# A change to a kernel

A Trainium2 kernel in Tile for eight cores. Each change is traced through the code before it is run; then its result is given, and at the end why.

## The reference

~~~python
import jax, jax.numpy as jnp
from jax import lax
import numpy as np
D_MODEL = 1024
BATCH = 1
SEQ = 256
DEPTH = 1
POOL_WIDTH = D_MODEL // 2
POOL_WINDOWS = (2, 4, 8, 16)
N_POOL_GROUPS = len(POOL_WINDOWS)
POOL_GROUP = POOL_WIDTH // N_POOL_GROUPS
N_HEADS = 8
HEAD_DIM = 64
ATTN_WIDTH = N_HEADS * HEAD_DIM
MOBA_BLOCK = 256
MOBA_TOPK = 3
Q_CHUNK = 32
D_FF = 4 * D_MODEL
N_BRANCHES = 2
IN_WIDTH = POOL_WIDTH + 3 * ATTN_WIDTH + N_BRANCHES * D_MODEL
EPS = 1e-6
NEG = -1e30
kernel_name = "hybrid_pool_moba_gated_block"
def rmsnorm(x, g):
    xf = x.astype(jnp.float32)
    y = xf * lax.rsqrt(jnp.mean(xf * xf, axis=-1, keepdims=True) + EPS) * g.astype(jnp.float32)
    return y.astype(x.dtype)
def alibi_slopes(n_heads):
    return jnp.asarray(2.0 ** (-8.0 * np.arange(1, n_heads + 1) / n_heads), dtype=jnp.float32)
def pool_mixer(p, pool_w, pool_scale):
    pf = p.astype(jnp.float32)
    B, S, _ = pf.shape
    cs = jnp.concatenate([jnp.zeros_like(pf[:, :1]), jnp.cumsum(pf, axis=1)], axis=1)
    t = jnp.arange(S)
    outs = []
    for g, w in enumerate(POOL_WINDOWS):
        sl = slice(g * POOL_GROUP, (g + 1) * POOL_GROUP)
        lo = jnp.maximum(t + 1 - w, 0)
        win_sum = cs[:, 1:, sl] - cs[:, lo, sl]
        count = jnp.minimum(t + 1, w).astype(jnp.float32)[None, :, None]
        outs.append(win_sum / count - pf[:, :, sl])
    y = jnp.stack(outs, axis=2)
    y = jnp.einsum('bsgc,gcd->bsgd', y, pool_w.astype(jnp.float32))
    y = y.reshape(B, S, POOL_WIDTH) * pool_scale.astype(jnp.float32)
    return y.astype(p.dtype)
def moba_attention(q, k, v):
    B, S, H, Dh = q.shape
    nb = -(-S // MOBA_BLOCK)
    s_pad = nb * MOBA_BLOCK
    qf = q.transpose(0, 2, 1, 3).astype(jnp.float32) * (HEAD_DIM ** -0.5)
    pad = ((0, 0), (0, 0), (0, s_pad - S), (0, 0))
    kf = jnp.pad(k.transpose(0, 2, 1, 3).astype(jnp.float32), pad)
    vf = jnp.pad(v.transpose(0, 2, 1, 3).astype(jnp.float32), pad)
    kb = kf.reshape(B, H, nb, MOBA_BLOCK, Dh)
    vb = vf.reshape(B, H, nb, MOBA_BLOCK, Dh)
    slope = alibi_slopes(H)[None, :, None, None]
    t = jnp.arange(S)
    qblk = t // MOBA_BLOCK
    k_sel = min(MOBA_TOPK, nb - 1)
    if k_sel > 0:
        kmean = jnp.mean(kb, axis=3)
        gate = jnp.einsum('bhsd,bhnd->bhsn', qf, kmean)
        past = jnp.arange(nb)[None, :] < qblk[:, None]
        gate = jnp.where(past[None, None], gate, NEG)
        _, sel = lax.top_k(gate, k_sel)
    else:
        sel = jnp.zeros((B, H, S, 0), dtype=jnp.int32)
    n_chunks = S // Q_CHUNK
    q_c = qf.reshape(B, H, n_chunks, Q_CHUNK, Dh).transpose(2, 0, 1, 3, 4)
    sel_c = sel.reshape(B, H, n_chunks, Q_CHUNK, k_sel).transpose(2, 0, 1, 3, 4)
    bi = jnp.arange(B)[:, None, None]
    hi = jnp.arange(H)[None, :, None]
    kpos_in = jnp.arange(MOBA_BLOCK)
    def chunk_attn(args):
        c, qc, selc = args
        tq = c * Q_CHUNK + jnp.arange(Q_CHUNK)
        own = (c * Q_CHUNK) // MOBA_BLOCK
        k_own = lax.dynamic_slice_in_dim(kf, own * MOBA_BLOCK, MOBA_BLOCK, axis=2)
        v_own = lax.dynamic_slice_in_dim(vf, own * MOBA_BLOCK, MOBA_BLOCK, axis=2)
        ks = own * MOBA_BLOCK + kpos_in
        dist = (tq[:, None] - ks[None, :]).astype(jnp.float32)
        s_own = jnp.einsum('bhqd,bhkd->bhqk', qc, k_own) - slope * dist[None, None]
        s_own = jnp.where((ks[None, :] <= tq[:, None])[None, None], s_own, NEG)
        scores = [s_own]
        idxs = []
        for j in range(k_sel):
            idx = selc[..., j]
            kg = kb[bi, hi, idx]
            kpos = idx[..., None] * MOBA_BLOCK + kpos_in
            d = (tq[None, None, :, None] - kpos).astype(jnp.float32)
            s = jnp.einsum('bhqd,bhqkd->bhqk', qc, kg) - slope * d
            s = jnp.where((idx < own)[..., None], s, NEG)
            scores.append(s)
            idxs.append(idx)
        p = jax.nn.softmax(jnp.concatenate(scores, axis=-1), axis=-1)
        out = jnp.einsum('bhqk,bhkd->bhqd', p[..., :MOBA_BLOCK], v_own)
        for j, idx in enumerate(idxs):
            vg = vb[bi, hi, idx]
            pj = p[..., (j + 1) * MOBA_BLOCK:(j + 2) * MOBA_BLOCK]
            out = out + jnp.einsum('bhqk,bhqkd->bhqd', pj, vg)
        return out
    out = lax.map(chunk_attn, (jnp.arange(n_chunks), q_c, sel_c))
    out = out.transpose(1, 0, 3, 2, 4).reshape(B, S, H * Dh)
    return out.astype(q.dtype)
def setup_float32(seed: int = 0) -> dict:
    key = jax.random.key(0)
    ks = jax.random.split(key, 16)
    f32 = jnp.float32
    def nrm(k, shape, fan_in):
        return jax.random.normal(k, shape, f32) * (fan_in ** -0.5)
    def gain(k, shape):
        return 1.0 + 0.02 * jax.random.normal(k, shape, f32)
    L = DEPTH
    return {
        "x": jax.random.normal(ks[0], (BATCH, SEQ, D_MODEL), f32),
        "norm_mix_pre": gain(ks[1], (L, D_MODEL)),
        "w_in": nrm(ks[2], (L, D_MODEL, IN_WIDTH), D_MODEL),
        "b_gate": 0.01 * jax.random.normal(ks[3], (L, N_BRANCHES * D_MODEL), f32),
        "pool_w": nrm(ks[4], (L, N_POOL_GROUPS, POOL_GROUP, POOL_GROUP), POOL_GROUP),
        "pool_scale": gain(ks[5], (L, POOL_WIDTH)),
        "w_branch_pool": nrm(ks[6], (L, POOL_WIDTH, D_MODEL), POOL_WIDTH),
        "w_branch_attn": nrm(ks[7], (L, ATTN_WIDTH, D_MODEL), ATTN_WIDTH),
        "w_out": nrm(ks[8], (L, D_MODEL, D_MODEL), D_MODEL),
        "norm_mix_post": gain(ks[9], (L, D_MODEL)),
        "norm_mlp_pre": gain(ks[10], (L, D_MODEL)),
        "w_up": nrm(ks[11], (L, D_MODEL, D_FF), D_MODEL),
        "w_down": nrm(ks[12], (L, D_FF, D_MODEL), D_FF),
        "norm_mlp_post": gain(ks[13], (L, D_MODEL)),
    }
def reference_float32(x, norm_mix_pre, w_in, b_gate, pool_w, pool_scale, w_branch_pool, w_branch_attn, w_out,
              norm_mix_post, norm_mlp_pre, w_up, w_down, norm_mlp_post):
    B, S, _ = x.shape
    h = x
    o_q = POOL_WIDTH
    o_k = o_q + ATTN_WIDTH
    o_v = o_k + ATTN_WIDTH
    o_g = o_v + ATTN_WIDTH
    for l in range(DEPTH):
        u = rmsnorm(h, norm_mix_pre[l])
        z = u @ w_in[l]
        p = z[..., :o_q]
        q = z[..., o_q:o_k].reshape(B, S, N_HEADS, HEAD_DIM)
        k = z[..., o_k:o_v].reshape(B, S, N_HEADS, HEAD_DIM)
        v = z[..., o_v:o_g].reshape(B, S, N_HEADS, HEAD_DIM)
        g = z[..., o_g:] + b_gate[l]
        g_pool, g_attn = g[..., :D_MODEL], g[..., D_MODEL:]
        y_pool = pool_mixer(p, pool_w[l], pool_scale[l]) @ w_branch_pool[l]
        y_attn = moba_attention(q, k, v) @ w_branch_attn[l]
        m = jax.nn.sigmoid(g_pool) * y_pool + jax.nn.sigmoid(g_attn) * y_attn
        h = h + rmsnorm(m @ w_out[l], norm_mix_post[l])
        u2 = rmsnorm(h, norm_mlp_pre[l])
        a = jnp.square(jax.nn.relu(u2 @ w_up[l]))
        h = h + rmsnorm(a @ w_down[l], norm_mlp_post[l])
    return h
_drawn_inputs = setup_float32
def setup_float32(seed=0):
    import zlib
    import numpy as np
    out = dict(_drawn_inputs(seed))
    spreads = {}
    factors = {'norm_mix_pre': 3.095,
     'b_gate': 23.742,
     'pool_scale': 10.784,
     'norm_mix_post': 10.387,
     'norm_mlp_pre': 44.023,
     'norm_mlp_post': 54.194}
    for name, (base, spread) in spreads.items():
        noise = np.random.default_rng([zlib.crc32(name.encode()), seed]).standard_normal(out[name].shape)
        drawn = base * np.exp(spread * noise) if base else spread * noise
        out[name] = __import__('jax').numpy.asarray(drawn.astype(out[name].dtype))
    for name, factor in factors.items():
        out[name] = (out[name] * factor).astype(out[name].dtype)
    return out
def setup_inputs():
    return {k: jnp.asarray(v).astype(jnp.bfloat16) for k, v in setup_float32(0).items()}
def reference(**inputs):
    out = reference_float32(**{k: v.astype(jnp.float32) for k, v in inputs.items()})
    return jax.tree.map(lambda v: v.astype(jnp.bfloat16), out)
~~~

## The kernel

This version passes the check below. Lines that stand in the diff are not repeated here, as marked.

~~~python
import numpy as np
import ml_dtypes
import concourse.bass as bass
from concourse import mybir
BF = mybir.dt.bfloat16
F32 = mybir.dt.float32
OP = mybir.AluOpType
AF = mybir.ActivationFunctionType
AX = mybir.AxisListType
ET = mybir.EngineType
GROUPS = [list(range(8))]
EPS = 1e-6
def input_shard_spec():
# ... lines 14 to 19 stand in the diff
def _tables():
    bf = ml_dtypes.bfloat16
    t = np.arange(256)
    p = np.arange(128)
    band = np.zeros((8, 128, 272), dtype=np.float32)
    aug = np.zeros((8, 2, 2, 256), dtype=np.float32)
    cf = np.zeros((8, 128, 18), dtype=np.float32)
    for c in range(8):
        w = 2 ** (c // 2 + 1)
        cnt = np.minimum(t + 1, w).astype(np.float32)
        s = t[:, None]
        full = ((s <= t[None, :]) & (s > t[None, :] - w)).astype(np.float32)
        full -= np.diag(cnt)
        full /= w
        band[c, :, 0:144] = full[0:128, 0:144]
        band[c, :, 144:272] = full[128:256, 128:256]
        slope = 2.0 ** -(c + 1)
        aug[c, 0, 0] = slope
        aug[c, 0, 1] = t
        aug[c, 1, 0] = -slope * t
        aug[c, 1, 1] = 1.0
        cf[c, :, 0:16] = 1.0
        cf[c, 0:64, 0:16] = (w / cnt)[None, 0:16]
        cf[c, :, 16] = 0.125 if c == 1 else 1.0
    tab = np.concatenate([band.astype(bf), cf.view(bf)], axis=2)
    return tab, aug.astype(bf)
def kernel(tc, ins, outs):
    nc = tc.nc
    tab_np, aug_np = _tables()
    tab_d = nc.inline_tensor(tab_np, name="ctab_band")
    aug_d = nc.inline_tensor(aug_np, name="ctab_aug")
    def after(dma, other):
        tc.add_manual_dep(
            dma.ins, other.ins.name,
            mybir.DependencyInfo(mybir.DependencyClass.Sync, mybir.DependencyReason.DATA), reason="load order")
    with tc.sbuf_pool(name="sb", bufs=1) as P, tc.psum_pool(name="ps", bufs=1) as PS, tc.manual_schedule(
        engines={ET.PE, ET.Activation, ET.DVE, ET.SP}
    ):
        cnt = [0]
        def bank(tag, shape, dt=F32):
            cnt[0] += 1
            return PS.tile(shape, dt, tag=tag, bufs=1, name=f"{tag}_{cnt[0]}")
        def sb(name, shape, dt=F32):
# ... lines 63 to 73 stand in the diff
        win = {}
        for k0, kn in ((0, 2), (2, 2), (4, 2), (6, 2)):
            wt = sb(f"win{k0}", [128, kn, 512], BF)
            nc.sync.dma_start(out=wt[:], in_=win_v[:, k0 : k0 + kn, :])
            for i in range(kn):
                win[k0 + i] = wt[:, i, :]
        ident = sb("ident", [128, 128], BF)
        mask = sb("mask", [128, 128], BF)
        nc.gpsimd.memset(ident[:], 0.0)
        nc.gpsimd.affine_select(out=ident[:], in_=ident[:], compare_op=OP.not_equal, fill=1.0, base=0,
                                pattern=[[-1, 128]], channel_multiplier=1)
        nc.gpsimd.memset(mask[:], 0.0)
        nc.gpsimd.affine_select(out=mask[:], in_=mask[:], compare_op=OP.is_ge, fill=-1e30, base=0,
                                pattern=[[-1, 128]], channel_multiplier=1)
        fw = sb("fw", [128, 256], BF)
        nc.vector.memset(fw[:], 0.0)
        epst = sb("epst", [128, 1])
        nc.vector.memset(epst[:], EPS)
        onesb = sb("onesb", [128, 128], BF)
        nc.vector.memset(onesb[:], 1.0)
        dmy = sb("dmy", [128, 1])
        fbox = [bank("fill", [128, 512])]
        def fill(n, cols=256):
            fbank = fbox[0]
            for _ in range(n):
                nc.tensor.matmul(fbank[:, 0:cols], fw[:, 0:128], fw[:, 0:cols], start=True, stop=True, skip_group_check=True)
        def trans(out, in_, n):
# ... lines 101 to 107 stand in the diff
        a32v = a32[:].rearrange("p j t -> p (j t)")
        m32p = bank("w2", [128, 128])
        nc.tensor.matmul(m32p[:], a32v, a32v, start=True, stop=True)
        m32 = sb("m32", [128, 128])
        nc.vector.tensor_copy(m32[:], m32p[:])
        fill(2)
# ... lines 114 to 146 stand in the diff
        tab = sb("tab", [128, 308], BF)
        nc.sync.dma_start(out=tab[:], in_=tab_d[pidr, :, :].rearrange("o p f -> (o p) f"))
        band = tab[:, 0:272]
        cf = tab[:, 272:308].bitcast(F32)
        poolw = sb("poolw", [128, 4, 128], BF)
        nc.sync.dma_start(out=poolw[:], in_=ins["pool_w"][0].rearrange("g (c b) d -> (g c) b d", b=4))
        aug = sb("aug", [2, 2, 256], BF)
        nc.sync.dma_start(out=aug[:], in_=aug_d[pidr, :, :, :].rearrange("o p a f -> (o p) a f"))
        wbp = sb("wbp", [128, 4, 2, 64], BF)
        for r in range(2):
# ... lines 157 to 172 stand in the diff
            lhsT = win[k].rearrange("p (q b) -> p b q", b=4)[:, b, :]
# ... lines 174 to 179 stand in the diff
            if k == 2:
                for h in range(2):
# ... lines 182 to 200 stand in the diff
            n = 0
            ze = {}
            for b in range(4):
                zmm(b, 5)
                zmm(b, 6)
                zmm(b, 7)
                ze[b] = nc.vector.tensor_tensor(out=zT[:, b, :], in0=zps[b][:], in1=rstd[:], op=OP.mult)
                n += bc(zr[b::4], zT[:, b, :], remote_sem=sem[0], rearrange="R (S a) t -> S a R t")
            cc.wait_inc(sem[0], n, acquire=[zr[:]])
            wba = sb("wba", [128, 8, 2, 64], BF)
            for r in range(2):
                d = nc.sync.dma_start(
                    out=wba[0:64, :, r, :],
# ... lines 214 to 222 stand in the diff
            pwp = bank("mm0", [128, 4, 128], BF)
            for b in range(4):
                trans(pwp[:, b, :], poolw[:, b, :], 128)
            pwT = sb("pwT", [128, 512], BF)
            nc.vector.tensor_tensor(
                out=pwT[:].rearrange("p (g c b) -> p b g c", g=4, b=4), in0=pwp[:].rearrange("p b (g c) -> p b g c", g=4),
# ... lines 229 to 236 stand in the diff
                w = 128 * (i + 1)
                qs = slice(128 * i, 128 * i + 128)
                nc.tensor.matmul(S[i][:, 0:w], aug[:, 0, qs], aug[:, 1, 0:w], start=True, stop=False, skip_group_check=True)
                nc.tensor.matmul(S[i][:, qs], ident[:], mask[:], start=False, stop=False, skip_group_check=True)
            w2ps = []
            def pw_cols(e):
                return pwT[:, 64 * e : 64 * e + 64]
            def w2mm(q):
                w2p = bank(f"mm{1 + q}", [128, 4, 128])
                for e in range(4):
                    ee = 4 * q + e
                    for i in range(2):
                        nc.tensor.matmul(
                            w2p[64 * i : 64 * i + 64, e, :], pw_cols(ee),
                            wbp[:, ee // 2, :, :].rearrange("p r d -> p (r d)"), start=True, stop=True,
                            tile_position=(0, 64 * i), skip_group_check=True)
                w2ps.append(w2p)
            fbox[0] = bank("fill", [128, 512])
            fill(3)
            for i in range(2):
                w = 128 * (i + 1)
                qs = slice(128 * i, 128 * i + 128)
                nc.tensor.matmul(S[i][:, 0:w], zr[:, 1, qs], zr[:, 2, 0:w], start=False, stop=True, skip_group_check=True)
            vt = bank("mm3", [128, 4, 64], BF)
            for h in range(2):
                trans(vt[:, h, :], zr[:, 3, 128 * h : 128 * h + 128], 64)
            for h in range(2):
                trans(vt[:, 2 + h, :], zr[:, 0, 128 * h : 128 * h + 128], 64)
            w2mm(0)
            w2mm(1)
            vp = sb("vp", [128, 4, 64], BF)
            nm = [sb(f"nm{i}", [128, 1]) for i in range(2)]
            rs = [sb(f"rs{i}", [128, 1]) for i in range(2)]
            ex = [sb(f"ex{i}", [128, 256], BF) for i in range(2)]
            pr = [sb(f"pr{i}", [128, 256], BF) for i in range(2)]
            th = sb("th", [128, 2, 256])
            def gate(w):
                for r in range(2):
                    e = 2 * w + r
                    nc.scalar.activation(th[64 * r : 64 * r + 64, w, :], zr[:, 4 + e, :], AF.Tanh, scale=0.5, bias=bgT[:, e : e + 1])
            for i in range(2):
                w = 128 * (i + 1)
                nc.vector.tensor_reduce(nm[i][:], S[i][:, 0:w], AX.X, OP.max, negate=True)
                exe = nc.scalar.activation(ex[i][:, 0:w], S[i][:, 0:w], AF.Exp, bias=nm[i][:], accum_out=rs[i][:])
            nc.vector.tensor_copy(vp[:], vt[:])
            pps = bank("mm0", [128, 128])
            hi = dict(tile_position=(0, 64), skip_group_check=True)
            nc.tensor.matmul(pps[64:128, :], vp[:, 3, :], band[:, 144:272], start=True, stop=False, **hi)
            nc.tensor.matmul(pps[64:128, 0:16], vp[:, 2, :], band[:, 128:144], start=False, stop=True, **hi)
            nc.tensor.matmul(pps[0:64, :], vp[:, 2, :], band[:, 0:128], start=True, stop=True, skip_group_check=True)
            plT = sb("plT", [128, 128], BF)
            for i in range(2):
                w = 128 * (i + 1)
                nc.vector.reciprocal(rs[i][:], rs[i][:])
                nc.vector.tensor_scalar(pr[i][:, 0:w], ex[i][:, 0:w], rs[i][:], 0.5, OP.mult, OP.mult)
            pt0 = bank("w2", [128, 128], BF)
            trans(pt0[:], pr[0][:, 0:128], 128)
            fill(2)
            pT0 = sb("pT0", [128, 128], BF)
            nc.scalar.copy(pT0[:], pt0[:])
            nc.vector.tensor_tensor(out=plT[:, 0:16], in0=pps[:, 0:16], in1=cf[:, 0:16], op=OP.mult)
            pe = nc.scalar.copy(plT[:, 16:128], pps[:, 16:128])
            n = bc(pbuf[:], plT[:], remote_sem=sem[1], repeat="R p t -> S p R t")
            cc.wait_inc(sem[1], n, acquire=[pbuf[:]])
            pt1 = bank("mm3", [128, 256], BF)
            for h in range(2):
                trans(pt1[:, 128 * h : 128 * h + 128], pr[1][:, 128 * h : 128 * h + 128], 128)
            fill(2)
            ops = [bank(("w1", "w0")[i], [128, 128]) for i in range(2)]
            oT = sb("oT", [128, 128], BF)
            nc.tensor.matmul(ops[0][0:64, :], vp[:, 0, :], pT0[:], start=True, stop=True)
            oe0 = nc.scalar.copy(oT[0:64, :], ops[0][0:64, :])
            nc.scalar.copy(w2b[:, 0:4, :], w2ps[0][:])
            pT1 = sb("pT1", [128, 256], BF)
            pte = nc.vector.tensor_copy(pT1[:], pt1[:])
# ... lines 312 to 329 stand in the diff
                    for i in range(2):
                        hs = slice(64 * i, 64 * i + 64)
                        nc.tensor.matmul(
                            ps[i][:], w(hs, e), src[hs, e, :], start=(e == 0), stop=(e == 7),
                            tile_position=(64 * i, 0), skip_group_check=True)
                return ps
            yp = branch(("mm0", "mm2"), lambda hs, e: w2b[hs, e, :], pbuf)
            for i in range(2):
# ... lines 338 to 408 stand in the diff
            nc.vector.tensor_scalar(es[:], r1[:], r1[:], EPS, OP.mult, OP.mult)
# ... lines 410 to 444 stand in the diff
                            downmm(j, m)
                else:
                    for j in range(4):
                        for m in range(4):
                            downmm(j, m)
                dT = sb(f"dT{h}", [128, 4, 256], BF)
# ... lines 451 to 466 stand in the diff
                    nc.tensor.matmul(fin[h][:], rv[h][:, r, :, :].rearrange("p j t -> p (j t)"), ident[:], start=(r == 0), stop=(r == 7))
                nc.scalar.activation(junk[:, fs], fin[h][:], AF.Square, scale=c2[:], accum_out=s3[:, h : h + 1])
                nc.vector.scalar_tensor_tensor(dg[:, fs], fin[h][:], c2[:], gmlp[:, fs], OP.mult, OP.mult)
            for h in range(2):
                nc.tensor.matmul(n3[:], m32[:], s3[:, h : h + 1], start=(h == 0), stop=(h == 1))
            r3 = sb("r3", [128, 1])
            nc.scalar.activation(r3[:], n3[:], AF.Sqrt, scale=1.0 / 1024, bias=epst[:])
            nc.vector.reciprocal(r3[:], r3[:])
            fo = sb("fo", [128, 256], BF)
# ... lines 476 to 483 stand in the diff
            eng.dma_start(out=out_v[j], in_=fb[j][:])
~~~

## The check

Each version is built for the chip and then run in the instruction-level simulator with its race detector on. The run must end, and the outputs must be finite and agree with the reference within bounds. A version can fail by a data race, a semaphore race, a deadlock, NaN or inf, wrong values, a read of memory that it has not written, or a refusal by the build. The simulator fills memory that was never written with NaN and refuses most reads of bytes that still belong to an earlier tile. Tile gives a tile its slot at its first write; tiles of one tag take their slots in the order in which the code first writes them, while other ready work may be reordered; a deadlock over slots is found when the kernel is built.

## Change 1, to the kernel above

~~~diff
--- before.py
+++ after.py
@@ -14,6 +14,7 @@
     allc = ("core_a", "core_b", "hbm")
     return {
         "w_in": (None, None, allc),
+        "w_out": (None, None, allc),
         "w_up": (None, None, allc),
         "w_down": (None, allc, None),
     }
@@ -63,11 +64,12 @@
             return P.tile(shape, dt, name=name)
         x = ins["x"][0]
         xt = [sb(f"xt{h}", [128, 1024], BF) for h in range(2)]
-        vec = sb("vec", [8, 128], BF)
-        vec23 = sb("vec23", [12, 128], BF)
+        vec = sb("vec", [16, 128], BF)
+        vec23 = sb("vec23", [6, 128], BF)
         gmix = sb("gmix", [128, 256], BF)
         gmlp = sb("gmlp", [128, 256], BF)
-        nc.scalar.dma_start(out=vec[:], in_=ins["norm_mix_pre"][0].rearrange("(k p) -> k p", p=128))
+        nc.scalar.dma_start(out=vec[0:8, :], in_=ins["norm_mix_pre"][0].rearrange("(k p) -> k p", p=128))
+        nc.scalar.dma_start(out=vec[8:16, :], in_=ins["norm_mlp_pre"][0].rearrange("(k p) -> k p", p=128))
         for h in range(2):
             nc.sync.dma_start(out=xt[h][:], in_=x[128 * h : 128 * h + 128, :])
         win_v = ins["w_in"][0].rearrange("(k p) n -> p k n", p=128)
@@ -101,7 +103,6 @@
             nc.tensor.transpose(out, in_, ident[0:n, 0:n])
         nc.scalar.activation(dmy[:], epst[:], AF.Sqrt)
         nc.gpsimd.dma_start(out=vec23[0:4, :], in_=ins["pool_scale"][0].rearrange("(k p) -> k p", p=128))
-        nc.gpsimd.dma_start(out=vec23[4:12, :], in_=ins["norm_mlp_pre"][0].rearrange("(k p) -> k p", p=128))
         fill(7)
         a32 = sb("a32", [32, 4, 32], BF)
         nc.vector.tensor_copy(a32[:], ident[0:32, 0:32].unsqueeze(1).to_broadcast([32, 4, 32]))
@@ -114,33 +115,29 @@
         xg = sb("xg", [128, 8, 256], BF)
         xsq = sb("xsq", [128, 1024], BF)
         sx = sb("sx", [128, 2])
-        g1ps = bank("mm0", [128, 8], BF)
-        g1T = sb("g1T", [128, 8])
-        trans(g1ps[:], vec[:], 8)
+        g1ps = bank("mm0", [128, 16], BF)
+        g1T = sb("g1T", [128, 16])
+        g2T = g1T[:, 8:16]
+        trans(g1ps[:], vec[:], 16)
         nc.vector.tensor_copy(g1T[:], g1ps[:])
         srt = sb("srt", [128, 2])
-        late = []
+        xtp = []
         for h in range(2):
             ts = slice(128 * h, 128 * h + 128)
-            tl = [
-                (0, 2, bank(("mm1", "mm2")[h], [128, 2, 128], BF)),
-                (2, 3, bank(f"w{h}", [128, 3, 128], BF)),
-                (5, 3, bank(("w2", "fill")[h], [128, 3, 128], BF)),
-            ]
+            tp = bank(f"w{h}", [128, 8, 128], BF)
+            xtp.append(tp)
             nc.scalar.activation(xsq[:], xt[h][:], AF.Square, accum_out=sx[:, h : h + 1])
-            for k0, kn, tp in tl:
+            for k0, kn in ((0, 2), (2, 3), (5, 3)):
                 for k in range(kn):
-                    trans(tp[:, k, :], xt[h][:, 128 * (k0 + k) : 128 * (k0 + k) + 128], 128)
+                    trans(tp[:, k0 + k, :], xt[h][:, 128 * (k0 + k) : 128 * (k0 + k) + 128], 128)
                 if k0 < 5:
                     nc.vector.tensor_tensor(
-                        out=xg[:, k0 : k0 + kn, ts], in0=tp[:],
+                        out=xg[:, k0 : k0 + kn, ts], in0=tp[:, k0 : k0 + kn, :],
                         in1=g1T[:, k0 : k0 + kn].unsqueeze(2).to_broadcast([128, kn, 128]), op=OP.mult)
-                else:
-                    late.append((ts, tp))
         nc.scalar.activation(srt[:], sx[:], AF.Sqrt, scale=1.0 / 1024, bias=epst[:])
-        for ts, tp in late:
-            for k in range(3):
-                nc.scalar.activation(xg[:, 5 + k, ts], tp[:, k, :], AF.Copy, scale=g1T[:, 5 + k : 6 + k])
+        for h in range(2):
+            for k in range(5, 8):
+                nc.scalar.activation(xg[:, k, 128 * h : 128 * h + 128], xtp[h][:, k, :], AF.Copy, scale=g1T[:, k : k + 1])
         nc.vector.reciprocal(srt[:], srt[:])
         pid = nc.sync.partition_id()
         pidr = bass.ds(pid, 1)
@@ -157,16 +154,18 @@
             nc.sync.dma_start(
                 out=wbp[:, :, r, :],
                 in_=ins["w_branch_pool"][0][:, bass.ds(pid * 64 + 512 * r, 64)].rearrange("(g p) d -> p g d", p=128))
-        wo = sb("wo", [128, 8, 1024], BF)
-        wo_v = ins["w_out"][0].rearrange("(r c d) n -> r d c n", r=2, c=8)
-        def load_wo(c0, c1, ev=None):
-            for c in range(c0, c1):
-                d = nc.sync.dma_start(out=wo[:, c, :], in_=wo_v[:, :, c, :])
-                if ev is not None:
-                    after(d, ev)
+        wup_v = ins["w_up"][0].rearrange("(k p) n -> p k n", p=128)
+        wup = sb("wup", [128, 8, 512], BF)
+        def load_wup(q, ev=None):
+            d = nc.sync.dma_start(out=wup[:, 2 * q : 2 * q + 2, :], in_=wup_v[:, 2 * q : 2 * q + 2, :])
+            if ev is not None:
+                after(d, ev)
         bgr = sb("bgr", [4, 64], BF)
         nc.sync.dma_start(out=bgr[:], in_=ins["b_gate"][0].rearrange("(w c) -> w c", w=4)[:, bass.ds(pid * 64, 64)])
-        load_wo(0, 2)
+        for i, name in ((4, "norm_mix_post"), (5, "norm_mlp_pre")):
+            nc.sync.dma_start(out=vec23[i : i + 1, :], in_=ins[name][0].rearrange("(k p) -> k p", p=128)[pidr, :])
+        load_wup(0)
+        load_wup(1)
         zps = [bank(f"mm{b}", [128, 256]) for b in range(4)]
         zT = sb("zT", [128, 4, 256], BF)
         def zmm(b, k):
@@ -174,6 +173,7 @@
             nc.tensor.matmul(zps[b][:], lhsT, xg[:, k, :], start=(k == 0), stop=(k == 7))
         rps = bank("w2", [128, 256])
         rstd = sb("rstd", [128, 256])
+        xg2 = sb("xg2", [128, 8, 256], BF)
         for k in range(5):
             for b in range(4):
                 zmm(b, k)
@@ -182,19 +182,27 @@
                     dgn = sb(f"dgn{h}", [128, 128], BF)
                     nc.vector.tensor_scalar(dgn[:], ident[:], srt[:, h : h + 1], None, OP.mult)
                     nc.tensor.matmul(rps[:, 128 * h : 128 * h + 128], onesb[:], dgn[:], start=True, stop=True)
+                for h, k0, kn in ((0, 0, 8), (1, 0, 4)):
+                    nc.vector.tensor_tensor(
+                        out=xg2[:, k0 : k0 + kn, 128 * h : 128 * h + 128], in0=xtp[h][:, k0 : k0 + kn, :],
+                        in1=g2T[:, k0 : k0 + kn].unsqueeze(2).to_broadcast([128, kn, 128]), op=OP.mult)
                 nc.scalar.activation(rstd[:], rps[:], AF.Copy, scale=cf[:, 16:17])
                 nc.scalar.activation(dmy[:], epst[:], AF.Exp)
+                for k in range(4, 8):
+                    nc.scalar.activation(xg2[:, k, 128:256], xtp[1][:, k, :], AF.Copy, scale=g2T[:, k : k + 1])
         zr = sb("zr", [64, 8, 256], BF)
         pbuf = sb("pbuf", [128, 8, 128], BF)
         obuf = sb("obuf", [128, 8, 128], BF)
-        mr = sb("mr", [128, 8, 32], BF)
-        hb = [sb(f"hb{i}", [128, 8, n], BF) for i, n in enumerate((64, 64, 128))]
+        mh = [sb(f"mh{i}", [128, 8, 128], BF) for i in range(2)]
+        hb = [sb(f"hb{i}", [128, 8, 128], BF) for i in range(2)]
+        ssr = sb("ssr", [128, 8, 2])
+        mor = sb("mor", [128, 8, 32], BF)
         rv = [sb(f"rv{h}", [128, 8, 4, 32], BF) for h in range(2)]
         fb = [sb(f"fb{j}", [32, 8, 256], BF) for j in range(4)]
         with tc.collective(
             replica_groups=GROUPS,
-            shared_outs=[a[:] for a in (zr, pbuf, obuf, mr, *hb, *rv, *fb)],
-            sems=15,
+            shared_outs=[a[:] for a in (zr, pbuf, obuf, *mh, *hb, ssr, mor, *rv, *fb)],
+            sems=16,
         ) as cc:
             sem = cc.sems
             bc = cc.remote_dma_broadcast_einops
@@ -214,9 +222,10 @@
                     in_=ins["w_branch_attn"][0][:, bass.ds(pid * 64 + 512 * r, 64)].rearrange("(e p) d -> p e d", p=64))
                 after(d, ze[1])
             nc.gpsimd.tensor_copy(wba[64:128], wba[0:64])
-            load_wo(2, 5, ze[1])
+            load_wup(2, ze[1])
+            load_wup(3, ze[1])
             v2ps = bank("w2", [128, 16], BF)
-            trans(v2ps[:, 0:12], vec23[:], 12)
+            trans(v2ps[:, 0:6], vec23[:], 6)
             trans(v2ps[0:64, 12:16], bgr[:], 4)
             psT = sb("psT", [128, 4])
             nc.vector.tensor_scalar(psT[:], v2ps[:, 0:4], 0.5, None, OP.mult)
@@ -229,8 +238,10 @@
                 in1=psT[:].unsqueeze(1).unsqueeze(3).to_broadcast([128, 4, 4, 32]), op=OP.mult)
             bgT = sb("bgT", [64, 4])
             nc.vector.tensor_scalar(bgT[:], v2ps[0:64, 12:16], 0.5, None, OP.mult)
-            g2T = sb("g2T", [128, 8])
-            nc.vector.tensor_copy(g2T[:], v2ps[:, 4:12])
+            gts = sb("gts", [128, 2])
+            nc.vector.tensor_copy(gts[:], v2ps[:, 4:6])
+            gg = sb("gg", [128, 1])
+            nc.gpsimd.tensor_tensor(out=gg[:], in0=gts[:, 0:1], in1=gts[:, 1:2], op=OP.mult)
             w2b = sb("w2b", [128, 8, 128], BF)
             S = [bank(f"w{i}", [128, 256]) for i in range(2)]
             for i in range(2):
@@ -312,18 +323,26 @@
             nc.tensor.matmul(ops[1][64:128, :], vp[:, 0, :], pT1[:, 0:128], start=True, stop=False, **hi)
             nc.tensor.matmul(ops[1][64:128, :], vp[:, 1, :], pT1[:, 128:256], start=False, stop=True, **hi)
             oe = nc.vector.tensor_copy(oT[64:128, :], ops[1][64:128, :])
+            uxp = [bank("w2", [128, 2, 256])]
+            def uxmm(m, r0=0, r1=8):
+                for r in range(r0, r1):
+                    nc.tensor.matmul(uxp[m // 2][:, m % 2, :], wup[:, r, 128 * m : 128 * m + 128], xg2[:, r, :],
+                                     start=(r == 0), stop=(r == 7), skip_group_check=True)
+            uxmm(0)
             nc.vector.tensor_copy(w2b[:, 4:8, :], w2ps[1][:])
             for i in range(2):
                 hs = slice(64 * i, 64 * i + 64)
                 n = bc(obuf[hs], oT[hs, :], remote_sem=sem[2 + i], repeat="R p t -> S p R t")
                 cc.wait_inc(sem[2 + i], n, acquire=[obuf[hs]])
-            load_wo(5, 8, pte)
+            wo = sb("wo", [128, 8, 128], BF)
+            wo_v = ins["w_out"][0].rearrange("(r c d) n -> r d c n", r=2, c=8)
+            for r in range(2):
+                after(nc.sync.dma_start(out=wo[64 * r : 64 * r + 64, :, :], in_=wo_v[r]), pte)
             gate(0)
             gate(1)
             nc.scalar.activation(dmy[:], epst[:], AF.Sqrt)
             mT = sb("mT", [128, 256], BF)
             tt = [sb(f"tt{w}", [128, 256], BF) for w in range(2)]
-            fill(3)
             def branch(tags, w, src):
                 ps = [bank(t, [128, 128]) for t in tags]
                 for e in range(8):
@@ -338,71 +357,105 @@
                 ts = slice(128 * i, 128 * i + 128)
                 t0e = nc.vector.scalar_tensor_tensor(tt[0][:, ts], th[:, 0, ts], 1.0, yp[i][:], OP.add, OP.mult)
             ya = branch(("mm3", "w1"), lambda hs, e: wba[hs, e, :, :].rearrange("p r d -> p (r d)"), obuf)
+            ux = sb("ux", [128, 4, 256])
             for i in range(2):
                 ts = slice(128 * i, 128 * i + 128)
                 nc.vector.scalar_tensor_tensor(tt[1][:, ts], th[:, 1, ts], 1.0, ya[i][:], OP.add, OP.mult)
-            def late_load(**kw):
-                after(nc.sync.dma_start(**kw), t0e)
+                me = nc.vector.tensor_tensor(out=mT[:, ts], in0=tt[0][:, ts], in1=tt[1][:, ts], op=OP.add)
+                n = bc(mh[i][:], mT[:, ts], remote_sem=sem[4 + i], repeat="R p t -> S p R t")
+                cc.wait_inc(sem[4 + i], n, acquire=[mh[i][:]])
+            def late_load(ev, **kw):
+                after(nc.sync.dma_start(**kw), ev)
             xres = sb("xres", [128, 256], BF)
-            def jt(t):
-                return t[:]
-            def brows(t, name):
-                late_load(out=jt(t), in_=ins[name][0].rearrange("(j f) -> j f", j=4).unsqueeze(1).to_broadcast([4, 32, 256]))
-            brows(gmix, "norm_mix_post")
-            late_load(out=jt(xres), in_=x[bass.ds(pid * 32, 32), :].rearrange("t (j f) -> j t f", j=4))
+            def brows(ev, t, name):
+                late_load(ev, out=t[:], in_=ins[name][0].rearrange("(j f) -> j f", j=4).unsqueeze(1).to_broadcast([4, 32, 256]))
+            brows(pte, gmix, "norm_mix_post")
+            late_load(pte, out=xres[:], in_=x[bass.ds(pid * 32, 32), :].rearrange("t (j f) -> j t f", j=4))
+            uxmm(1)
+            uxp.append(bank("mm1", [128, 2, 256]))
+            for m in range(2):
+                nc.vector.tensor_copy(ux[:, m, :], uxp[0][:, m, :])
+            uxmm(2)
+            mo = [bank(t, [128, 128]) for t in ("w0", "mm0")]
+            moG = sb("moG", [128, 256], BF)
+            mob = sb("mob", [128, 256], BF)
+            sq = sb("sq", [128, 256], BF)
             for i in range(2):
                 ts = slice(128 * i, 128 * i + 128)
-                me = nc.vector.tensor_tensor(out=mT[:, ts], in0=tt[0][:, ts], in1=tt[1][:, ts], op=OP.add)
-            n = bc(mr[:], mT[:].rearrange("p (s t) -> p s t", s=8), remote_sem=sem[4], rearrange="R p S t -> S p R t")
-            cc.wait_inc(sem[4], n, acquire=[mr[:]])
-            wup_v = ins["w_up"][0].rearrange("(j h p) n -> p h j n", p=128, h=2)
-            wup = [sb(f"wup{h}", [128, 4, 512], BF) for h in range(2)]
-            for h in range(2):
-                for q in range(2 - h):
-                    nc.sync.dma_start(out=wup[h][:, 2 * q : 2 * q + 2, :], in_=wup_v[:, h, 2 * q : 2 * q + 2, :])
-            mo = bank("w0", [128, 256])
-            for c in range(8):
-                for j in range(4):
-                    nc.tensor.matmul(
-                        mo[32 * j : 32 * j + 32, :], mr[:, c, :], wo[:, c, 256 * j : 256 * j + 256],
-                        start=(c == 0), stop=(c == 7), tile_position=(0, 32 * j), skip_group_check=True)
-            junk = sb("junk", [128, 256])
-            s1 = sb("s1", [128, 1])
-            nc.scalar.activation(junk[:], mo[:], AF.Square, accum_out=s1[:])
-            fill(2)
-            n1 = bank("w1", [128, 1])
-            nc.tensor.matmul(n1[:], m32[:], s1[:], start=True, stop=True)
-            fill(3)
-            mg = sb("mg", [128, 256])
-            nc.vector.tensor_tensor(out=mg[:], in0=mo[:], in1=gmix[:], op=OP.mult)
-            r1 = sb("r1", [128, 1])
-            nc.scalar.activation(r1[:], n1[:], AF.Sqrt, scale=1.0 / 1024, bias=epst[:])
-            h1b = sb("h1b", [128, 256], BF)
-            hT = sb("hT", [128, 2, 128], BF)
-            for h in range(2):
-                fs = slice(128 * h, 128 * h + 128)
-                nc.vector.scalar_tensor_tensor(h1b[:, fs], xres[:, fs], r1[:], mg[:, fs], OP.mult, OP.add)
-            for h in range(2):
-                fs = slice(128 * h, 128 * h + 128)
-                htp = bank(("w2", "mm1")[h], [128, 128], BF)
-                trans(htp[:], h1b[:, fs], 128)
-                for i, j0, jn in (((0, 0, 2), (1, 2, 2)), ((2, 0, 4),))[h]:
-                    js = slice(32 * j0, 32 * (j0 + jn))
-                    he = nc.vector.tensor_tensor(
-                        out=hT[:, h, js].rearrange("p (j t) -> p j t", j=jn),
-                        in0=htp[:, js].rearrange("p (j t) -> p j t", j=jn),
-                        in1=g2T[:].rearrange("p (j h) -> p h j", h=2)[:, h, j0 : j0 + jn].unsqueeze(2).to_broadcast([128, jn, 32]), op=OP.mult)
-                    n = bc(hb[i][:], hT[:, h, js], remote_sem=sem[6 + i], repeat="R p f -> S p R f")
-                    cc.wait_inc(sem[6 + i], n, acquire=[hb[i][:]])
-            after(nc.sync.dma_start(out=wup[1][:, 2:4, :], in_=wup_v[:, 1, 2:4, :]), he)
+                for c in range(8):
+                    nc.tensor.matmul(mo[i][:], wo[:, c, :], mh[i][:, c, :], start=(c == 0), stop=(c == 7))
+                he = nc.vector.tensor_scalar(moG[:, ts], mo[i][:], gg[:], None, OP.mult)
+                n = bc(hb[i][:], moG[:, ts], remote_sem=sem[6 + i], repeat="R p t -> S p R t")
+                cc.wait_inc(sem[6 + i], n, acquire=[hb[i][:]])
+                nc.scalar.activation(sq[:, ts], mo[i][:], AF.Square)
+                nc.scalar.copy(mob[:, ts], mo[i][:])
+            nc.vector.tensor_copy(ux[:, 2, :], uxp[1][:, 0, :])
+            uxmm(3, 0, 4)
+            ssp = bank("w1", [128, 2])
+            for i in range(2):
+                nc.tensor.matmul(ssp[:, i : i + 1], sq[:, 128 * i : 128 * i + 128], onesb[:, 0:1], start=True, stop=True, skip_group_check=True)
+            uxmm(3, 4, 8)
+            ss = sb("ss", [128, 2])
+            nc.vector.tensor_copy(ss[:], ssp[:])
+            n = bc(ssr[:], ss[:], remote_sem=sem[8], repeat="R p t -> S p R t")
+            cc.wait_inc(sem[8], n, acquire=[ssr[:]])
+            n = bc(mor[:], mob[:].rearrange("p (s t) -> p s t", s=8), remote_sem=sem[9], rearrange="R p S t -> S p R t")
+            cc.wait_inc(sem[9], n, acquire=[mor[:]])
+            nc.scalar.copy(ux[:, 3, :], uxp[1][:, 1, :])
             wdn = [sb(f"wdn{i}", [128, 2, 1024], BF) for i in range(2)]
             wdn_v = ins["w_down"][0].rearrange("(m p) n -> p m n", p=128)
             for i in range(2):
                 for q in range(2):
                     d = nc.sync.dma_start(out=wdn[i][:, q, :], in_=wdn_v[:, 2 * i + q, :])
                     after(d, he)
-            brows(gmlp, "norm_mlp_post")
-            fill(7)
+            brows(he, gmlp, "norm_mlp_post")
+            sv = sb("sv", [128, 2])
+            nc.vector.tensor_reduce(sv[:], ssr[:].rearrange("p r i -> p i r"), AX.X, OP.add)
+            nc.scalar.activation(sv[:], sv[:], AF.Sqrt, scale=1.0 / 1024, bias=epst[:])
+            dgs = sb("dgs", [128, 2, 128], BF)
+            for i in range(2):
+                nc.vector.tensor_scalar(dgs[:, i, :], ident[:], sv[:, i : i + 1], None, OP.mult)
+            aps = [bank(t, [128, 256]) for t in ("w0", "mm0", "w2", "mm1")]
+            aT = sb("aT", [128, 4, 256], BF)
+            def upmm(m, i):
+                for r in range(8):
+                    nc.tensor.matmul(
+                        aps[m][:, 128 * i : 128 * i + 128], wup[:, r, 128 * m : 128 * m + 128], hb[i][:, r, :],
+                        start=(i == 0 and r == 0), stop=False, skip_group_check=True)
+            mot = bank("mm3", [128, 256])
+            upmm(0, 0)
+            upmm(1, 0)
+            for r in range(8):
+                j, h = r // 2, r % 2
+                nc.tensor.matmul(
+                    mot[32 * j : 32 * j + 32, 128 * h : 128 * h + 128], mor[:, r, :], ident[:],
+                    start=True, stop=True, tile_position=(0, 32 * j), skip_group_check=True)
+            mots = sb("mots", [128, 256])
+            nc.scalar.copy(mots[:], mot[:])
+            junk = sb("junk", [128, 256])
+            s1 = sb("s1", [128, 1])
+            nc.scalar.activation(junk[:], mots[:], AF.Square, accum_out=s1[:])
+            upmm(2, 0)
+            sbc = bank("mm2", [128, 256])
+            for i in range(2):
+                nc.tensor.matmul(sbc[:, 128 * i : 128 * i + 128], onesb[:], dgs[:, i, :], start=True, stop=True, skip_group_check=True)
+            uxs = sb("uxs", [128, 4, 256], BF)
+            for m in range(4):
+                nc.vector.tensor_tensor(out=uxs[:, m, :], in0=sbc[:], in1=ux[:, m, :], op=OP.mult)
+            upmm(3, 0)
+            mg = sb("mg", [128, 256])
+            nc.vector.tensor_tensor(out=mg[:], in0=mots[:], in1=gmix[:], op=OP.mult)
+            ru = [sb(f"ru{m}", [128, 256]) for m in range(4)]
+            r1 = sb("r1", [128, 1])
+            for m in range(4):
+                upmm(m, 1)
+                nc.tensor.matmul(aps[m][:], ident[:], uxs[:, m, :], start=False, stop=True, skip_group_check=True)
+                nc.scalar.activation(ru[m][:], aps[m][:], AF.Relu)
+                nc.vector.tensor_tensor(out=aT[:, m, :], in0=aps[m][:], in1=ru[m][:], op=OP.mult)
+                if m == 0:
+                    n1 = bank("w1", [128, 1])
+                    nc.tensor.matmul(n1[:], m32[:], s1[:], start=True, stop=True)
+                    nc.scalar.activation(r1[:], n1[:], AF.Sqrt, scale=1.0 / 1024, bias=epst[:])
             h1 = sb("h1", [128, 256])
             nc.vector.scalar_tensor_tensor(h1[:], xres[:], r1[:], mg[:], OP.mult, OP.add)
             es = sb("es", [128, 1])
@@ -410,35 +463,20 @@
             nc.vector.reciprocal(r1[:], r1[:])
             s2 = sb("s2", [128, 1])
             nc.scalar.activation(junk[:], h1[:], AF.Square, accum_out=s2[:])
-            aps = [bank(f"mm{m}", [128, 256]) for m in range(4)]
-            aT = sb("aT", [128, 4, 256], BF)
-            def upmm(m, h, j):
-                rhs = hb[2][:, :, 32 * j : 32 * j + 32] if h else hb[j // 2][:, :, 32 * (j % 2) : 32 * (j % 2) + 32]
-                nc.tensor.matmul(
-                    aps[m][:].rearrange("p (r t) -> p r t", r=8), wup[h][:, j, 128 * m : 128 * m + 128], rhs,
-                    start=(h == 0 and j == 0), stop=(h == 1 and j == 3))
-            for j in range(4):
-                for m in range(4):
-                    upmm(m, 0, j)
-                if j == 1:
+            nc.scalar.activation(h1[:], h1[:], AF.Copy, scale=r1[:])
+            for h in range(2):
+                if h == 0:
+                    dpp = [bank(t, [128, 2, 256]) for t in ("mm2", "mm3")]
+                    dps = [dpp[j % 2][:, j // 2, :] for j in range(4)]
+                else:
+                    dps = [bank(t, [128, 256])[:] for t in ("w0", "mm0", "w2", "mm1")]
                     n2 = bank("w1", [128, 1])
                     nc.tensor.matmul(n2[:], m32[:], s2[:], start=True, stop=True)
                     c2 = sb("c2", [128, 1])
-                    nc.vector.tensor_scalar(c2[:], n2[:], 1.0 / 1024, es[:], OP.mult, OP.add)
-                    nc.vector.reciprocal(c2[:], c2[:])
-                    nc.scalar.activation(h1[:], h1[:], AF.Copy, scale=r1[:])
-            ru = [sb(f"ru{m}", [128, 256]) for m in range(4)]
-            for m in range(4):
-                for j in range(4):
-                    upmm(m, 1, j)
-                nc.scalar.activation(ru[m][:], aps[m][:], AF.Relu)
-                nc.vector.tensor_tensor(out=aT[:, m, :], in0=aps[m][:], in1=ru[m][:], op=OP.mult)
-            for h in range(2):
-                dps = [bank(((("w0", "w1", "w2", "fill"), ("mm0", "mm1", "mm2", "mm3"))[h])[j], [128, 256]) for j in range(4)]
                 def downmm(j, m):
                     c0 = 256 * j + 128 * h
                     nc.tensor.matmul(
-                        dps[j][:], wdn[m // 2][:, m % 2, c0 : c0 + 128], aT[:, m, :], start=(m == 0), stop=(m == 3))
+                        dps[j], wdn[m // 2][:, m % 2, c0 : c0 + 128], aT[:, m, :], start=(m == 0 and (h == 1 or j < 2)), stop=(m == 3), skip_group_check=True)
                 if h == 0:
                     for m in range(4):
                         for j in range(4):
@@ -451,16 +489,18 @@
                 n = 0
                 for j in range(4):
                     if j % 2 == 1:
-                        nc.scalar.copy(dT[:, j, :], dps[j][:])
+                        nc.scalar.copy(dT[:, j, :], dps[j])
                     else:
-                        nc.vector.tensor_copy(dT[:, j, :], dps[j][:])
+                        nc.vector.tensor_copy(dT[:, j, :], dps[j])
                     n += bc(rv[h][:, :, j, :], dT[:, j, :].rearrange("p (s t) -> p s t", s=8),
-                            remote_sem=sem[9 + h], rearrange="R p S t -> S p R t")
-                cc.wait_inc(sem[9 + h], n, acquire=[rv[h][:]])
+                            remote_sem=sem[10 + h], rearrange="R p S t -> S p R t")
+                cc.wait_inc(sem[10 + h], n, acquire=[rv[h][:]])
+            nc.vector.tensor_scalar(c2[:], n2[:], 1.0 / 1024, es[:], OP.mult, OP.add)
+            nc.vector.reciprocal(c2[:], c2[:])
             s3 = sb("s3", [128, 2])
             dg = sb("dg", [128, 256])
-            fin = [bank(f"w{h}", [128, 128]) for h in range(2)]
-            n3 = bank("w2", [128, 1])
+            fin = [bank(("w1", "fill")[h], [128, 128]) for h in range(2)]
+            n3 = bank("mm3", [128, 1])
             for h in range(2):
                 fs = slice(128 * h, 128 * h + 128)
                 for r in range(8):
@@ -476,8 +516,8 @@
             nc.vector.scalar_tensor_tensor(fo[:], dg[:], r3[:], h1[:], OP.mult, OP.add)
             for j in range(4):
                 js = slice(32 * j, 32 * j + 32)
-                n = bc(fb[j][:], fo[js, :], remote_sem=sem[11 + j], repeat="R p f -> S p R f")
-                cc.wait_inc(sem[11 + j], n, acquire=[fb[j][:]])
+                n = bc(fb[j][:], fo[js, :], remote_sem=sem[12 + j], repeat="R p f -> S p R f")
+                cc.wait_inc(sem[12 + j], n, acquire=[fb[j][:]])
         out_v = outs[0][0].rearrange("(r t) (j f) -> j t r f", t=32, f=256)
         for j in range(4):
             eng = nc.sync if j % 2 == 0 else nc.scalar
~~~

### Trace

1. Hunks in order:
 - The spec shards `w_out`'s last axis.
 - `vec` becomes [16,128] and `vec23` [6,128].
 - The transposes of `x` go to two whole banks `w0`/`w1`; `late` goes.
 - `wup` ([128,8,512]) loads early; `vec23` rows 4 and 5 come from SP.
 - `xg2` is new.
 - `mr` becomes `mh`; `hb` is two buffers; `ssr` and `mor` are new; sems=16.
 - `gts`/`gg` are new.
 - `uxmm` goes to `w2` and `mm1`; `wo` is [128,8,128].
 - The out-projection is rewritten by columns, with `ssr`, `sv`, `sbc`, `uxs`, `mot`.
 - The up-projection goes to tags `w0,mm0,w2,mm1`.
 - The down-projection packs h=0 into `mm2,mm3`; `fin`/`n3` tags and sem numbers shift.

2. Shards. `wo` rows receive `wo_v[r]`, of shape d=64, c=8, n. With 8-way column sharding n = 1024/8 = 128, which equals the tile. The passing code indexes its tables by `pid` and scales core 1 as the q columns, so core c holds column block c. `w_out` block c is then channels 128c..128c+127, matching `[pidr, :]` of the (8,128) views for `gg`.

3. `vec`: two DMAs fill rows 0:8 and 8:16, and `trans(g1ps[:], vec[:], 16)` reads all 16. `g2T` = `g1T[:, 8:16]` is written by that one copy. `vec23`: rows 0:4 from GpSimd, 4 and 5 from SP; the transpose of 6 fills `v2ps[:, 0:6]`. Columns 6:12 are never read: the readers take 0:4, 4:6 and 12:16. The column count is even.

4. Banks `w0`/`w1` early. [128,8,128] bf16 is 2048 B, exactly a bank. Could PE write chunk k=2..4 while DVE reads chunk 0..1 of the same bank? Both are accesses of one Tile tile, and Tile serializes two engines on one bank of a tensor. The same covers DVE and ACT both reading `xtp[1]`. The last readers are the `xg2` writes; `S` takes the tags afterwards. `xg2` coverage: h=0 k 0..7 on DVE, h=1 k 0..3 on DVE and 4..7 on ACT: complete before `uxmm(0)`.

5. `uxmm`. `uxp[0]` holds m=0 at columns 0:256 and m=1 at 256:512 of `w2`. `uxmm(1)` at r=0 has start=True, clearing bits of the whole bank. Does that damage m=0? The Trainium skill (PSUM) states that only bits are cleared, not data, and m=0's chain ended at r=7, so nothing accumulates there again. `uxmm(3, 0, 4)` likewise clears after m=2 is finished; the `ssp` matmuls between its halves are in `w1`. `uxmm(3)` also follows the DVE copy of `ux[:, 2, :]`, whose DVE predecessor `moG` for i=1 needs only earlier PE work. That closes a possible cycle.

6. Exchanges. `mh[i]` gets mT[:, ts] from all eight cores; partition (r d) and slot c match `wo`'s "(r c d)". `mo[i]` is then 128 channels by 128 tokens. `hb[i][:, r, :]` carries channels 128r+p, and `wup[:, r, :]` rows are 128r+p; `xg2[:, r, :]` the same. Semaphores: 0, 1, 2-3, 4-5 (`mh`), 6-7 (`hb`), 8, 9, 10-11 (`rv`), 12-15 (`fb`): 16 distinct, none shared by two streams.

7. Algebra. The old code fed x·std + mo·gmix, times g2, to `w_up`. The new code sums `wup`ᵀ(mo·gmix·g2) with std·`wup`ᵀ(x·g2). `ssp[:, i]` = column sums of squares with tokens on partitions; `ssr` has 8 partials; the reduce over r gives [128,2]; `sv` = sqrt(sum/1024+EPS). `onesb`ᵀ·`dgs` puts sv[t] in column t on all partitions. `uxs` is added through `ident`. Scale is unchanged, so `es` and `c2` still hold. Roundings of `mob`, `uxs` and `dgs` to bf16 are of the size that `h1b` and `dgn` already had.

8. Up accumulation. `upmm(m, 0)` r=0 starts and clears the bank, writing 0:128. `upmm(m, 1)` at r=0 has start=False onto 128:256: the bits there are clear, so it overwrites; r=1..7 add. The ident matmul over 0:256 finds all bits set and adds. Nothing else starts in that bank meanwhile: `mot` is `mm3`, `sbc` `mm2`, `n1` `w1`.

9. Down, h=0. j=0,2 share `mm2`, j=1,3 share `mm3`. The loop is m outer: m=0, j=0 starts `mm2`; j=1 starts `mm3`; j=2 and j=3 have start=False on clear bits and overwrite. m=1..3 accumulate. For h=1 each j has its own bank and starts at m=0.

10. Tag order. `w0`: xtp, S, ops, mo[0], aps[0], dps. `mm0`: g1ps, zps, pwp, pps, yp[0], mo[1], aps[1], dps. `w2`: m32p, rps, v2ps, pt0, uxp[0], aps[2], dps. `mm1`: zps, w2ps[0], uxp[1], aps[3], dps. `mm3`: …, ya[0], mot, dpp[1], n3. `w1`: …, ya[1], ssp, n1, n2, fin[0]. Does any PE write wait for a reader queued behind it? `upmm(3, 0)` needs `ux[:, 3, :]`, ahead of `sv` on ACT. `n2` needs `s2`, from `h1` after `r1`, whose n1 is issued in the m=0 trip. `fin[0]` needs `c2`, on DVE after the `dT` copies, which need only down matmuls already issued. No cycle.

11. Operands. `gg` on GpSimd reads SBUF only. `uxs` and `aT` have one PSUM input each. `mot` writes partitions 32j with `tile_position=(0, 32 * j)`; its h=1 start clears bits only, and all eight blocks cover [128,256]. `c2` and `n2` are bound in the h=1 trip before use. SBUF falls: `wo` goes from 16 KiB to 2 KiB per partition, while `xg2`, `ux`, `mh` and the extra small tiles add about 14 KiB.

12. Weighing. No fault follows. The riskiest access is the second half of `aps`, written without start; it is closed by `start=(i == 0 and r == 0)` having cleared that bank beforehand. The packed `dpp` closes in the same manner. What remains open is the internals of `cc` with sixteen semaphores and small f32 messages, where nothing printed points to a failure. The forecast is that it passes.

Verdict before the run: it passes the check (chance of passing: 79 in 100).

### Result

The version passed the check.

## Why change 1 passed

A near version gave wrong values:

~~~text
AssertionError: relative error 8.907629e-01 > 2e-2
assert 0.8907629449719614 < 0.02
~~~

From that version to this one:

~~~diff
--- before.py
+++ after.py
@@ -422,5 +422,5 @@
                     nc.tensor.matmul(
                         aps[m][:, 128 * i : 128 * i + 128], wup[:, r, 128 * m : 128 * m + 128], hb[i][:, r, :],
-                        start=(r == 0), stop=False, skip_group_check=True)
+                        start=(i == 0 and r == 0), stop=False, skip_group_check=True)
             mot = bank("mm3", [128, 256])
             upmm(0, 0)
@@ -477,5 +477,5 @@
                     c0 = 256 * j + 128 * h
                     nc.tensor.matmul(
-                        dps[j], wdn[m // 2][:, m % 2, c0 : c0 + 128], aT[:, m, :], start=(m == 0), stop=(m == 3), skip_group_check=True)
+                        dps[j], wdn[m // 2][:, m % 2, c0 : c0 + 128], aT[:, m, :], start=(m == 0 and (h == 1 or j < 2)), stop=(m == 3), skip_group_check=True)
                 if h == 0:
                     for m in range(4):
~~~

The near version differs only in the start flags of PSUM banks that hold two accumulation groups. The Trainium skill (PSUM) states the deciding rule: a starting matmul clears the written-bits of the whole 2 KiB bank in the quadrants it writes, not the data. A later matmul without start then overwrites wherever the bit is clear.

`aps[m]` takes token half 0 in columns 0:128 and half 1 in 128:256, then `ident[:], uxs[:, m, :]` adds over 0:256. With `start=(i == 0 and r == 0)` the bank is cleared once, so half 1's first matmul overwrites clear columns and half 0 keeps its bits.

In the near version, `start=(r == 0)` starts again at i=1. That clears half 0's bits, and the `ident` matmul then replaces half 0's sum with `uxs` alone.

The packed `dpp` banks fail alike. With `start=(m == 0)`, j=2 clears j=0's bits in `mm2` and j=3 clears j=1's in `mm3`, so at m=1 the m=0 terms of j=0 and j=1 are lost. `(h == 1 or j < 2)` prevents this.

The result is finite and wrong, which fits the relative error of 8.907629e-01. The message names no line, and one run does not show how much each edit contributed. `skip_group_check=True` stands on both matmuls.

On a chip. No chip run of this version is shown, and a pass in the simulator leaves that open.

The trace in hindsight. Step 8 decided it, with step 9 for the packed banks. Both trace the start flags that the near version lacks.

Step 11 is false in "SBUF falls" and in "add about 14 KiB". `wo` saves 14336 bytes per partition. `xg2`, `ux` and `mh` alone take 12288; with `ssr`, `mor`, `moG`, `mob`, `sq`, `uxs`, `dgs`, `mots`, the smaller tiles and the wider `g1T` the additions reach 18044. Removing `mr`, `h1b`, `hT` and the old `g2T` tile gives back 1568. Before padding, SBUF therefore grows by about 2.1 KiB; the pass shows that it fits.

Step 2 inferred which column block a core holds, and step 12 left the sixteen semaphores open. The pass settles both for the check.

To carry over. When a change packs two accumulation groups into one PSUM bank, follow the start flags in issue order: a group still to be added to must not be followed by another group's start in the same bank and quadrants.
